# A change to a kernel

A Trainium2 kernel in Tile for eight cores. Each change is traced through the code before it is run; then its result is given, and at the end why.

## The inputs

From the reference program:

~~~python
D_MODEL = 1024
BATCH = 1
SEQ = 256
DEPTH = 2
HEAD_DIM = 64
Q_BLOCK = 128
A_HEADS = 4
A_QK = A_HEADS * 2 * HEAD_DIM
A_V = A_HEADS * 2 * HEAD_DIM
B_HEADS = 8
B_W = B_HEADS * HEAD_DIM
GRID_W = 64
NA_ROWS_MAX = 8
NA_COLS = 16
C_HEADS = 8
C_W = C_HEADS * HEAD_DIM
C_CONFIGS = ((128, 1), (512, 4), (2048, 16))
T5_BUCKETS = 32
T5_MAX_DIST = 1024
T5_HEADS = A_HEADS + C_HEADS
D_FF = 2816
N_BRANCH = 3
IN_SPLITS = [A_QK, A_QK, A_V, B_W, B_W, B_W, C_W, C_W, C_W]
IN_COLS = sum(IN_SPLITS) + N_BRANCH * D_MODEL
EPS = 1e-6
kernel_name = "hybrid_gated_diff_na_dilated_encoder"
_drawn_inputs = setup_float32
def setup_float32(seed: int = 0) -> dict:
    key = jax.random.key(0)
    ks = jax.random.split(key, 26)
    nrm = lambda k, shape, s: jax.random.normal(k, shape, jnp.float32) * s
    gain = lambda k, shape: 1.0 + 0.05 * jax.random.normal(k, shape, jnp.float32)
    D = D_MODEL
    return {
        "x": nrm(ks[0], (BATCH, SEQ, D), 1.0),
        "g_ff1": gain(ks[1], (DEPTH, D)),
        "w1_ff1": nrm(ks[2], (DEPTH, D, D_FF), D ** -0.5),
        "w3_ff1": nrm(ks[3], (DEPTH, D, D_FF), D ** -0.5),
        "w2_ff1": nrm(ks[4], (DEPTH, D_FF, D), D_FF ** -0.5),
        "g_mix": gain(ks[5], (DEPTH, D)),
        "w_in": nrm(ks[6], (DEPTH, D, IN_COLS), D ** -0.5),
        "lam_q1": nrm(ks[7], (DEPTH, HEAD_DIM), 0.1),
        "lam_k1": nrm(ks[8], (DEPTH, HEAD_DIM), 0.1),
        "lam_q2": nrm(ks[9], (DEPTH, HEAD_DIM), 0.1),
        "lam_k2": nrm(ks[10], (DEPTH, HEAD_DIM), 0.1),
        "subln_g": gain(ks[11], (DEPTH, 2 * HEAD_DIM)),
        "na_rpb": nrm(ks[12], (DEPTH, B_HEADS, 2 * NA_ROWS_MAX - 1, 2 * NA_COLS - 1), 0.5),
        "t5_table": nrm(ks[13], (T5_BUCKETS, T5_HEADS), 0.5),
        "w_br_a": nrm(ks[14], (DEPTH, A_V, D), A_V ** -0.5),
        "w_br_b": nrm(ks[15], (DEPTH, B_W, D), B_W ** -0.5),
        "w_br_c": nrm(ks[16], (DEPTH, C_W, D), C_W ** -0.5),
        "w_o": nrm(ks[17], (DEPTH, D, D), D ** -0.5),
        "g_ff2": gain(ks[18], (DEPTH, D)),
        "w1_ff2": nrm(ks[19], (DEPTH, D, D_FF), D ** -0.5),
        "w3_ff2": nrm(ks[20], (DEPTH, D, D_FF), D ** -0.5),
        "w2_ff2": nrm(ks[21], (DEPTH, D_FF, D), D_FF ** -0.5),
        "g_final": gain(ks[22], (D,)),
    }
def setup_float32(seed=0):
    import zlib
    import numpy as np
    out = dict(_drawn_inputs(seed))
    spreads = {}
    factors = {'lam_q2': 5.341}
    for name, (base, spread) in spreads.items():
        noise = np.random.default_rng([zlib.crc32(name.encode()), seed]).standard_normal(out[name].shape)
        drawn = base * np.exp(spread * noise) if base else spread * noise
        out[name] = __import__('jax').numpy.asarray(drawn.astype(out[name].dtype))
    for name, factor in factors.items():
        out[name] = (out[name] * factor).astype(out[name].dtype)
    return out
def setup_inputs():
    return {k: jnp.asarray(v).astype(jnp.bfloat16) for k, v in setup_float32(0).items()}
~~~

## The kernel

This version passes the check below. Parts that the changes do not touch are left out, as marked.

~~~python
import math
from contextlib import ExitStack
import ml_dtypes
import numpy as np
import concourse.bass as bass
from concourse import mybir
BF = mybir.dt.bfloat16
F32 = mybir.dt.float32
I32 = mybir.dt.int32
ALU = mybir.AluOpType
ACT = mybir.ActivationFunctionType
AX = mybir.AxisListType
GROUPS = [list(range(8))]
NEG = -1.0e30
EPS = 1e-6
MAGIC = 1597463007
C2, C1, C0 = (float(c) for c in np.polyfit(*(lambda t: (t, t ** -0.5))(1.0 + 0.0715 * np.cos((np.arange(64) + 0.5) * np.pi / 64)), 2))
# ... lines 18 to 29 stand in the diff
    n = np.abs(rel)
    nf = np.maximum(n, 1).astype(np.float32)
    large = 8 + (np.log(nf / np.float32(8)) / np.float32(math.log(1024 / 8)) * np.float32(8)).astype(np.int32)
    large = np.minimum(large, 15)
    return np.where(rel > 0, 16, 0) + np.where(n < 8, n, large)
def constants():
    parts, at = [], {}
    def put(name, a):
        full = np.zeros((128, a.shape[1]), np.float32)
        full[: a.shape[0]] = a
        at[name] = (sum(p.shape[1] for p in parts), a.shape[1])
        parts.append(full)
    eye = np.eye(128, dtype=np.float32)
    put("eye", eye)
    put("flip", eye[::-1])
# ... lines 45 to 51 stand in the diff
    ok = (kc[None] >= start[:, None]) & (kc[None] < start[:, None] + 16)
    put("keep", ok.astype(np.float32))
    put("drop", np.where(ok, 0.0, NEG).astype(np.float32))
    rel = np.arange(512) - 255
    mult = (np.abs(rel) <= 64) * 1 + (rel % 4 == 0) * 1 + (rel % 16 == 0) * 1
    logc = np.where(mult > 0, np.log(np.maximum(mult, 1)), NEG).astype(np.float32)
    hi = logc.astype(ml_dtypes.bfloat16).astype(np.float32)
    hot = (t5_buckets(rel)[None] == np.arange(32)[:, None]).astype(np.float32)
    hot = np.concatenate([hot, hi[None], (logc - hi)[None]], 0)
    return np.concatenate(parts, 1).astype(ml_dtypes.bfloat16), at, hot.astype(ml_dtypes.bfloat16)
def kernel(tc, ins, outs):
    nc = tc.nc
    out = outs[0]
    V, S, T = nc.vector, nc.scalar, nc.tensor
    table, at, hot_np = constants()
    table_d = nc.inline_tensor(table, name="ctab")
    hot_d = nc.inline_tensor(hot_np, name="chot")
    with ExitStack() as st:
        wp = st.enter_context(tc.sbuf_pool(name="weights", bufs=1))
        ap = st.enter_context(tc.sbuf_pool(name="acts", bufs=1))
        rp = st.enter_context(tc.sbuf_pool(name="rot", bufs=2))
        r1 = st.enter_context(tc.sbuf_pool(name="half", bufs=1))
        pm = st.enter_context(tc.psum_pool(name="pm", bufs=3))
        py = st.enter_context(tc.psum_pool(name="py", bufs=2))
# ... lines 76 to 112 stand in the diff
        qa = ap.tile([128, 2, 128], BF, name="qa")
        qb = ap.tile([128, 2, 128], BF, name="qb")
# ... lines 115 to 165 stand in the diff
        gown = ap.tile([128, 8], BF, name="gown")
        lam_in = ap.tile([128, 2, 4, 64], BF, name="lam_in")
        bias_b = ap.tile([128, 2, 2, 4, 64], BF, name="bias_b")
        bias_a = ap.tile([64, 2, 256], BF, name="bias_a")
        bias_c = ap.tile([128, 2, 2, 256], BF, name="bias_c")
# ... lines 171 to 203 stand in the diff
            r = rp.tile([128, 1], F32, name="rs_r")[0:rows]
            V.tensor_scalar(y.bitcast(I32), v.bitcast(I32), -0.5, float(MAGIC), op0=ALU.mult, op1=ALU.add)
            V.tensor_scalar(t, y, v, y, op0=ALU.mult, op1=ALU.mult)
            V.tensor_scalar(r, t, C2, C1, op0=ALU.mult, op1=ALU.add)
            V.tensor_scalar(r, r, t, C0, op0=ALU.mult, op1=ALU.add)
            return y, r
        def mean_eps(total, n):
            v = rp.tile([128, 1], F32, name="rs_v")
            V.tensor_scalar(v[:], total, 1.0 / n, EPS, op0=ALU.mult, op1=ALU.add)
            return v[:]
        class Norm:
            pass
        def newton(nm, column=False):
            y, t = rsqrt_cols(nm.v)
            nm.dg = rp.tile([128, 128], BF, name="diag")
            V.tensor_scalar(nm.dg[:], const("eye"), y, t, op0=ALU.mult, op1=ALU.mult)
            if column:
                nm.rs = rp.tile([128, 1], F32, name="rs")
                V.tensor_tensor(nm.rs[:], y, t, op=ALU.mult)
        def spread(nm):
            bp = bank(px, "x")
            T.matmul(bp[:, 0:128], ones[:], nm.dg[:], start=True, stop=True)
# ... lines 226 to 262 stand in the diff
        def own_residual():
            V.tensor_copy(gvec[:, 0:7], gown[:, 0:7])
            for scale, e in reye.items():
                V.tensor_scalar(e[:], const("eye"), 1.0 / scale, None, op0=ALU.mult)
            b = bank(px, "x")
            for t in range(2):
                T.matmul(b[:, 128 * t:128 * t + 128], x_own[:, t, :], const("eye"), start=t == 0, stop=t == 1)
            for t in range(2):
                V.tensor_copy(xres[t][:], b[:, 128 * t:128 * t + 128])
        coef = ap.tile([128, 2], F32, name="coef")
        gsub = ap.tile([128, 2], F32, name="gsub")
        def tables():
# ... lines 275 to 281 stand in the diff
                sm = ap.tile([128, 4], F32, name=f"lamsm{l}")
                V.tensor_tensor(pr[:], lam_in[:, l, 0:4:2, :], lam_in[:, l, 1:4:2, :], op=ALU.mult)
                V.reduce_sum(sm[:, 0:2], pr[:], axis=AX.X)
                S.activation(sm[:, 2:4], sm[:, 0:2], ACT.Exp)
                V.memset(coef[:, l:l + 1], 1.0)
# ... lines 287 to 349 stand in the diff
                V.tensor_tensor(s[0:n], bs[c][0:n, 0:256].rearrange("p (a r) -> p a r", a=2), N[t].bc[0:n].unsqueeze(1).to_broadcast([n, 2, 128]), op=ALU.mult)
                th = rp.tile([128, 128], F32, name="th")
                S.activation(th[0:n], s[0:n, 0, :], ACT.Tanh, scale=0.5)
                return n, th, s
            def prod(n, th, s):
                u = rp.tile([128, 128], BF, name="u")
                V.tensor_tensor(u[0:n], s[0:n, 0, :], s[0:n, 1, :], op=ALU.mult)
                return n, th, u
# ... lines 358 to 374 stand in the diff
            for j in range(2):
                up(1, j, k0, 8)
            run("up1")
            a0 = prod(*act(0))
# ... lines 379 to 381 left out
            run("mid")
            a1 = prod(*a1)
            up(2, 1, k0, 8)
            a2 = act(2)
# ... lines 386 to 413 stand in the diff
            b = bank()
            order = (256, 384, 0, 128)
            for i, c0 in enumerate(order):
                for k in range(8):
                    T.matmul(b[:, c0:c0 + 128], w[:, k, c0:c0 + 128], h[:, k, :], start=(i == 0 and k == 0), stop=(i == 3 and k == 7))
            hooks[0]()
            bv = bank()
            for k in range(8):
                T.matmul(bv[:, 0:256], h[:, k, :], w[:, k, 512:768], start=k == 0, stop=k == 7)
            hooks[1]()
            bc, rs = N[t].bc, N[t].rs
            V.tensor_tensor(kt[:, :, 128 * t:128 * t + 128], b[:, 256:512].rearrange("p (a r) -> p a r", a=2), bc[:].unsqueeze(1).to_broadcast([128, 2, 128]), op=ALU.mult)
            par = pidv % 2
            for m in range(2):
                ps = slice(64 * m, 64 * m + 64)
                V.scalar_tensor_tensor(qa[ps, t, 64 * m:64 * m + 64], b[ps, bass.ds(par * 64, 64)], 0.125, bc[ps, bass.ds(par * 64, 64)], op0=ALU.mult, op1=ALU.mult)
            V.scalar_tensor_tensor(qb[0:64, t, :], b[0:64, 128:256], 0.125, bc[0:64], op0=ALU.mult, op1=ALU.mult)
            V.scalar_tensor_tensor(qc[64:128, t, :], b[64:128, 128:256], 0.125, bc[64:128], op0=ALU.mult, op1=ALU.mult)
            S.activation(vt[:, t, 0:192], bv[:, 0:192], ACT.Copy, scale=rs[:, 0:1])
            S.activation(vt[:, t, 320:384], bv[:, 192:256], ACT.Copy, scale=rs[:, 0:1])
        def gates(l, t, hold=False):
            w = W["mix", l][0]
            h = N[t].x
            b = bank()
            def part(n):
                for k in range(8):
                    T.matmul(b[:, 128 * n:128 * n + 128], w[:, k, 768 + 128 * n:896 + 128 * n], h[:, k, :], start=(n == 0 and k == 0), stop=(n == 2 and k == 7 and not hold))
            return b, part
        def warm(b, n, end=False):
            for i in range(n):
                T.matmul(b[:, 384:512], const("eye"), const("eye"), start=False, stop=end and i == n - 1)
        def gates_act(t, b):
            z = r1.tile([128, 3, 128], BF, name=f"z{t}")
            V.tensor_tensor(z[:], b[:, 0:384].rearrange("p (n r) -> p n r", n=3), N[t].bc[:].unsqueeze(1).to_broadcast([128, 3, 128]), op=ALU.mult)
            tg = r1.tile([128, 384], F32, name=f"tg{t}")
# ... lines 449 to 489 left out
                V.tensor_scalar(db[:, i, :], const("eye"), rd[:, i:i + 1], None, op0=ALU.mult)
# ... lines 491 to 509 left out
        def values_a(sa):
            b = bank(px, "x")
            for kh in range(2):
                T.matmul(b[:, 0:128], sa[:, kh, :, :], vt[:, kh, 0:128], start=kh == 0, stop=kh == 1)
            on = rp.tile([128, 128], BF, name="on")
            sq = rp.tile([128, 128], F32, name="sqa")
            ss = rp.tile([128, 1], F32, name="ssa")
            of = rp.tile([128, 128], F32, name="of")
            V.tensor_copy(of[:], b[:, 0:128])
            V.scalar_tensor_tensor(sq[:], of[:], 1.0, of[:], op0=ALU.mult, op1=ALU.mult, accum_out=ss[:])
            nc.gpsimd.tensor_copy(on[:], of[:])
            return on, ss
        def norm_a(l, on, ss):
            y, t = rsqrt_cols(mean_eps(ss[:], 128))
            dg = rp.tile([128, 128], BF, name="dga")
            V.tensor_scalar(dg[:], const("eye"), y, t, op0=ALU.mult, op1=ALU.mult)
            bt = bank(px, "x")
            T.matmul(bt[:, 0:128], on[:], dg[:], start=True, stop=True)
            o = r1.tile([128, 128], BF, name="oa")
            V.tensor_scalar(o[:], bt[:, 0:128], gsub[:, l:l + 1], None, op0=ALU.mult)
            return o
        def merge(l, t, oa, obc, tg):
            _, wa, wb, wc, wo = W["mix", l]
            b = bank()
            for i, w in enumerate((wb, wc)):
                for h in range(8):
                    T.matmul(b[:, 128 + 128 * i:256 + 128 * i], w[:, h, :], obc[:, h, :], start=(i == 0 and h == 0), stop=False)
            for h in range(4):
# ... lines 538 to 571 stand in the diff
            X.scales(1, True)
            tg = [gates_act(0, g0)]
            qkv(l, 1, (lambda: spread(N[1]), lambda: None))
            sa = [scores_a(l, t) for t in range(2)]
# ... lines 576 to 580 left out
            da.append(diag_a(l, inverse(pa[1][1], 1, "a")))
            nb.append(row_max(sb[1], 2, "b"))
            pb = [exps(sb[t], nb[t], 2, "b") for t in range(2)]
            g1, part = gates(l, 1, True)
            part(0)
# ... lines 586 to 589 left out
            part(1)
            db0 = diag_bc(inverse(pb[0][1], 2, "b"))
            on, ss = values_a(sat)
            sb0 = turn_bc(pb[0][0], db0)
            part(2)
            db1 = diag_bc(inverse(pb[1][1], 2, "b"))
            sb1 = turn_bc(pb[1][0], db1)
            warm(g1, 4)
            ob = [values_bc(0, sb0)]
            oa = norm_a(l, on, ss)
# ... lines 600 to 664 stand in the diff
~~~

## The check

Each version is built for the chip and then run in the instruction-level simulator with its race detector on. The run must end, and the outputs must be finite and agree with the reference within bounds. A version can fail by a data race, a semaphore race, a deadlock, NaN or inf, wrong values, a read of memory that it has not written, or a refusal by the build. The simulator fills memory that was never written with NaN and refuses most reads of bytes that still belong to an earlier tile. Tile gives a tile its slot at its first write; tiles of one tag take their slots in the order in which the code first writes them, while other ready work may be reordered; a deadlock over slots is found when the kernel is built.

## Change 1, to the kernel above

~~~diff
--- before.py
+++ after.py
@@ -18,12 +18,11 @@
 CORES = ("core_a", "core_b", "hbm")
 def input_shard_spec():
     cols = (None, None, CORES)
-    rows = (None, CORES, None)
     return {
-        "w1_ff1": cols, "w3_ff1": cols, "w2_ff1": rows,
-        "w1_ff2": cols, "w3_ff2": cols, "w2_ff2": rows,
-        "w_o": rows,
-        "g_mix": (None, CORES), "g_ff2": (None, CORES),
+        "w1_ff1": cols, "w3_ff1": cols, "w2_ff1": cols,
+        "w1_ff2": cols, "w3_ff2": cols, "w2_ff2": cols,
+        "w_o": cols, "w_br_a": cols, "w_br_b": cols, "w_br_c": cols,
+        "g_mix": (None, CORES), "g_ff2": (None, CORES), "g_final": (CORES,),
     }
 def t5_buckets(rel):
     rel = np.asarray(rel)
@@ -45,7 +44,6 @@
     e64 = np.eye(64, dtype=np.float32)
     put("flip2", np.concatenate([e64[::-1], e64[::-1]], 1))
     put("eye2", np.concatenate([e64, e64], 0))
-    put("blk", np.kron(np.eye(16, dtype=np.float32), np.ones((8, 8), np.float32)))
     c = 63 - np.arange(128) % 64
     start = np.clip(c - 8, 0, 48)
     kc = np.arange(64)
@@ -76,37 +74,30 @@
         px = st.enter_context(tc.psum_pool(name="px", bufs=3))
         dp = st.enter_context(tc.tile_pool(name="dram", bufs=1, space=bass.MemoryType.DRAM))
         st.enter_context(tc.manual_schedule())
-        pid = nc.sync.partition_id()
         pidv = nc.vector.partition_id()
         def bank(pool=pm, tag="mm"):
             return pool.tile([128, 512], F32, name=tag)
-        x_nat = [r1.tile([128, 8, 128], BF, name=f"ball{t}")[:].rearrange("p k r -> p (k r)") for t in range(2)]
         grow = ap.tile([1, 1024], BF, name="grow")
         S.dma_start(out=grow[:], in_=ins["g_ff1"][0:1, :])
-        for t in range(2):
-            nc.sync.dma_start(out=x_nat[t], in_=ins["x"][0, 128 * t:128 * t + 128, :])
         ctab = ap.tile([128, table.shape[1]], BF, name="ctab")
         eye = ap.tile([128, 128], BF, name="eye")
         S.dma_start(out=eye[:], in_=table_d[:, 0:128])
-        small = nc.gpsimd.dma_start
-        pidp = nc.gpsimd.partition_id()
         hot = ap.tile([34, 512], BF, name="hot")
         S.dma_start(out=hot[:], in_=hot_d[:, :])
         tab2 = ap.tile([34, 2], BF, name="tab2")
         V.memset(tab2[:, 0:1], 0.0)
         V.memset(tab2[:, 1:2], 1.0)
-        small(out=tab2[0:32, 0:1], in_=ins["t5_table"][:, bass.ds(pidp // 2, 1)])
-        small(out=tab2[0:32, 1:2], in_=ins["t5_table"][:, bass.ds(pidp + 4, 1)])
+        x_nat = [r1.tile([128, 8, 128], BF, name=f"ga{t}0")[:].rearrange("p k r -> p (k r)") for t in range(2)]
         def const(name, p=128):
             if name == "eye":
                 return eye[0:p, :]
             o, n = at[name]
             return ctab[0:p, o:o + n]
         throttled = []
-        def load(dst, src, throttle=True):
+        def load(dst, src, throttle=3):
             i = nc.sync.dma_start(out=dst, in_=src)
-            if throttle and len(throttled) >= 3:
-                tc.add_manual_dep(i.ins, throttled[-3].ins.name, mybir.DependencyInfo(mybir.DependencyClass.Sync, mybir.DependencyReason.DATA), reason="few loads in flight")
+            if throttle and len(throttled) >= throttle:
+                tc.add_manual_dep(i.ins, throttled[-throttle].ins.name, mybir.DependencyInfo(mybir.DependencyClass.Sync, mybir.DependencyReason.DATA), reason="few loads in flight")
             throttled.append(i)
             return i
         W = {}
@@ -115,51 +106,60 @@
         qc = ap.tile([128, 2, 128], BF, name="qc")
         vt = ap.tile([128, 2, 384], BF, name="vt")
         kt = ap.tile([128, 2, 256], BF, name="kt")
-        sel = ap.tile([128, 1024], BF, name="sel")
         wbc = [[wp.tile([128, 8, 128], BF, name=f"{z}{l}") for z in ("wb", "wc")] for l in range(2)]
         ones = ap.tile([128, 128], BF, name="ones")
         V.memset(ones[:], 1.0)
-        for z in (qa[:], qb[:], qc[:], vt[:], sel[:]):
+        for z in (qa[:], qb[:], qc[:], vt[:]):
             V.memset(z, 0.0)
-        for l in range(2):
-            V.memset(wbc[l][0][64:128, :, :], 0.0)
-            V.memset(wbc[l][1][0:64, :, :], 0.0)
         def load_ff(name, l, first=False):
             w1 = wp.tile([128, 8, 352], BF, name=f"w1_{name}{l}")
             w3 = wp.tile([128, 8, 352], BF, name=f"w3_{name}{l}")
-            w2 = wp.tile([128, 3, 1024], BF, name=f"w2_{name}{l}")
+            w2 = wp.tile([128, 8, 3, 128], BF, name=f"w2_{name}{l}")
             s1 = ins[f"w1_{name}"][l].rearrange("(k p) f -> p k f", p=128)
             s3 = ins[f"w3_{name}"][l].rearrange("(k p) f -> p k f", p=128)
+            if first:
+                nc.sync.dma_start(out=x_nat[0], in_=ins["x"][0, 0:128, :])
             for q in range(2):
                 ks = slice(4 * q, 4 * q + 4)
-                load(w1[:, ks, :], s1[:, ks, :], not first)
-                load(w3[:, ks, :], s3[:, ks, :], not first)
-            s2 = ins[f"w2_{name}"][l]
-            load(w2[:, 0:2, :], s2[0:256, :].rearrange("(c p) d -> p c d", p=128), not first)
-            load(w2[0:96, 2, :], s2[256:352, :], not first)
+                load(w1[:, ks, :], s1[:, ks, :], 0 if first else 2)
+                load(w3[:, ks, :], s3[:, ks, :], 0 if first else 2)
+            if first:
+                nc.sync.dma_start(out=x_nat[1], in_=ins["x"][0, 128:256, :])
+            s2 = ins[f"w2_{name}"][l].rearrange("(r q) d -> r q d", r=8)
+            for h in range(2):
+                rs = slice(4 * h, 4 * h + 4)
+                load(w2[:, rs, 0:2, :].rearrange("p r c d -> p r (c d)"), s2[rs, 0:256, :].rearrange("r (p c) d -> p r (c d)", c=2), 0 if first else 2)
+            load(w2[0:96, :, 2, :], s2[:, 256:352, :].rearrange("r p d -> p r d"), 0 if first else 2)
             W[name, l] = (w1, w3, w2)
         def load_mix(l):
             w = wp.tile([128, 8, 1152], BF, name=f"win{l}")
             src = ins["w_in"][l].rearrange("(k p) c -> p k c", p=128)
             wv = w[:, :, 0:768].rearrange("p k (t c) -> p k t c", t=3)
             ha = pid // 2
+            few = 3 if l == 0 else 2
+            def halves(dst, s):
+                for q in range(2):
+                    load(dst[:, 4 * q:4 * q + 4], s[:, 4 * q:4 * q + 4], few)
             for t in (1, 0, 2):
-                load(wv[:, :, t, 0:128], src[:, :, bass.ds(ha * 128 + 512 * t, 128)])
-                load(wv[:, :, t, 128:192], src[:, :, bass.ds(pid * 64 + 1536 + 512 * t, 64)])
-                load(wv[:, :, t, 192:256], src[:, :, bass.ds(pid * 64 + 3072 + 512 * t, 64)])
+                halves(wv[:, :, t, 0:128], src[:, :, bass.ds(ha * 128 + 512 * t, 128)])
+                load(wv[:, :, t, 128:192], src[:, :, bass.ds(pid * 64 + 1536 + 512 * t, 64)], few)
+                load(wv[:, :, t, 192:256], src[:, :, bass.ds(pid * 64 + 3072 + 512 * t, 64)], few)
+                if l == 0 and t == 0:
+                    bias_loads()
+            for n in range(3):
+                halves(w[:, :, 768 + 128 * n:896 + 128 * n], src[:, :, bass.ds(pid * 128 + 4608 + 1024 * n, 128)])
             if l == 0:
-                bias_loads()
-            for n in range(3):
-                load(w[:, :, 768 + 128 * n:896 + 128 * n], src[:, :, bass.ds(pid * 128 + 4608 + 1024 * n, 128)])
+                lambda_loads()
             wa = wp.tile([128, 4, 128], BF, name=f"wa{l}")
             wb, wc = wbc[l]
-            load(wb[0:64, :, :], ins["w_br_b"][l, :, bass.ds(pid * 128, 128)].rearrange("(h p) d -> p h d", p=64))
-            load(wc[64:128, :, :], ins["w_br_c"][l, :, bass.ds(pid * 128, 128)].rearrange("(h p) d -> p h d", p=64))
-            load(wa[:], ins["w_br_a"][l, :, bass.ds(pid * 128, 128)].rearrange("(h p) d -> p h d", p=128))
-            wo = wp.tile([128, 1024], BF, name=f"wo{l}")
-            load(wo[:], ins["w_o"][l])
+            load(wb[0:64, :, :], ins["w_br_b"][l].rearrange("(h p) d -> p h d", p=64), 2)
+            load(wc[64:128, :, :], ins["w_br_c"][l].rearrange("(h p) d -> p h d", p=64), 2)
+            load(wa[:], ins["w_br_a"][l].rearrange("(h p) d -> p h d", p=128), 2)
+            wo = wp.tile([128, 8, 128], BF, name=f"wo{l}")
+            halves(wo[:], ins["w_o"][l].rearrange("(r p) d -> p r d", p=128))
             W["mix", l] = (w, wa, wb, wc, wo)
         load_ff("ff1", 0, first=True)
+        pid = nc.sync.partition_id()
         fhl = ap.tile([2, 2, 512], BF, name="fhl")
         fd = dp.tile([4, 512], BF, name="fd")
         x_own = ap.tile([128, 2, 128], BF, name="x_own")
@@ -171,33 +171,34 @@
         gfin = ap.tile([128, 128], BF, name="gfin")
         GI = {("mix", 0): 0, ("mix", 1): 1, ("ff2", 0): 2, ("ff2", 1): 3, ("ff1", 1): 4}
         def own_loads():
-            small(out=gown[:, 4:5], in_=ins["g_ff1"][1, bass.ds(pidp * 128, 128)].unsqueeze(1))
-            small(out=x_own[:], in_=ins["x"][0, :, bass.ds(pidp * 128, 128)].rearrange("(t p) d -> p t d", p=128))
+            q = nc.sync.dma_start
+            q(out=gown[:, 0:2], in_=ins["g_mix"][:, :].rearrange("l p -> p l"))
+            q(out=gown[:, 4:5], in_=ins["g_ff1"][1, bass.ds(pid * 128, 128)].unsqueeze(1))
+            q(out=x_own[:], in_=ins["x"][0, :, bass.ds(pid * 128, 128)].rearrange("(t p) d -> p t d", p=128))
+            q(out=gown[:, 2:4], in_=ins["g_ff2"][:, :].rearrange("l p -> p l"))
+            q(out=gown[:, 5:7], in_=ins["subln_g"][:, :].rearrange("l p -> p l"))
+            q(out=tab2[0:32, 0:1], in_=ins["t5_table"][:, bass.ds(pid // 2, 1)])
+            q(out=tab2[0:32, 1:2], in_=ins["t5_table"][:, bass.ds(pid + 4, 1)])
+        def bias_loads():
+            q = nc.sync.dma_start
+            q(out=fd[:].rearrange("(a b) f -> a b f", a=2), in_=fhl[:])
+            q(out=ctab[:], in_=table_d[:, :])
             rpb = ins["na_rpb"]
             for half in range(2):
                 for P in range(2):
-                    src = rpb[0].flatten()[bass.ds(pidp * 465 + (6 - 2 * half + P) * 31 - 48, 1)]
+                    src = rpb[0].flatten()[bass.ds(pid * 465 + (6 - 2 * half + P) * 31 - 48, 1)]
                     for l in range(2):
-                        small(out=bias_b[64 * P:64 * P + 64, l, half, :, :], in_=bass.AP(tensor=src.tensor, offset=src.offset + 3720 * l, ap=[[1, 64], [31, 4], [1, 64]]))
-        def gain_loads():
-            q = nc.sync.dma_start
-            q(out=gown[:, 0:2], in_=ins["g_mix"][:, :].rearrange("l p -> p l"))
-            q(out=gown[:, 2:4], in_=ins["g_ff2"][:, :].rearrange("l p -> p l"))
-            q(out=gown[:, 5:7], in_=ins["subln_g"][:, :].rearrange("l p -> p l"))
-            q(out=fd[:].rearrange("(a b) f -> a b f", a=2), in_=fhl[:])
-            src = fd[0:1, bass.ds((1 - pidp % 2) * 64, 256)]
-            small(out=bias_a[:], in_=bass.AP(tensor=src.tensor, offset=src.offset, ap=[[1, 64], [128, 2], [1, 256]]))
-        def bias_loads():
-            nc.sync.dma_start(out=ctab[:], in_=table_d[:, :])
+                        q(out=bias_b[64 * P:64 * P + 64, l, half, :, :], in_=bass.AP(tensor=src.tensor, offset=src.offset + 3720 * l, ap=[[1, 64], [31, 4], [1, 64]]))
+            src = fd[0:1, bass.ds((1 - pid % 2) * 64, 256)]
+            q(out=bias_a[:], in_=bass.AP(tensor=src.tensor, offset=src.offset, ap=[[1, 64], [128, 2], [1, 256]]))
             fda = fd[:]
             for b in range(2):
-                nc.sync.dma_start(out=bias_c[:, :, b, :], in_=bass.AP(tensor=fda.tensor, offset=fda.offset + (2 + b) * 512, ap=[[1, 128], [128, 2], [1, 256]]))
+                q(out=bias_c[:, :, b, :], in_=bass.AP(tensor=fda.tensor, offset=fda.offset + (2 + b) * 512, ap=[[1, 128], [128, 2], [1, 256]]))
         def lambda_loads():
             for i, nm in enumerate(("lam_q1", "lam_k1", "lam_q2", "lam_k2")):
                 nc.sync.dma_start(out=lam_in[:, :, i, :], in_=ins[nm][:, :].partition_broadcast(128))
         def final_loads():
-            gf = ins["g_final"]
-            nc.sync.dma_start(out=gfin[:], in_=bass.AP(tensor=gf[:].tensor, offset=gf[:].offset, ap=[[0, 16], [128, 8], [1, 128]]))
+            nc.sync.dma_start(out=gfin[:], in_=ins["g_final"][:].partition_broadcast(128))
         def rsqrt_cols(v, rows=128):
             y = rp.tile([128, 1], F32, name="rs_y")[0:rows]
             t = rp.tile([128, 1], F32, name="rs_t")[0:rows]
@@ -226,37 +227,36 @@
             nm.bc = rp.tile([128, 128], F32, name="bc")
             S.copy(nm.bc[:], bp[:, 0:128])
         N = [Norm(), Norm()]
-        gb = [bank(py, "y"), bank(py, "y")]
-        for q in range(2):
-            T.matmul(gb[q][:], ones[0:1, :], grow[:, 512 * q:512 * q + 512], start=True, stop=True)
+        gcol = ap.tile([128, 8], F32, name="gcol")
+        def first_gain():
+            b = bank(px, "x")
+            for k in range(8):
+                T.matmul(b[:, k:k + 1], grow[0:1, 128 * k:128 * k + 128], ones[0:1, 0:1], start=k == 0, stop=k == 7)
+            V.tensor_copy(gcol[:], b[:, 0:8])
         def first(t):
             h = rp.tile([128, 8, 128], BF, name=f"xall{t}")
-            xg0 = rp.tile([128, 8, 128], BF, name=f"ya{t}")[:].rearrange("p k r -> p (k r)")
             for q in range(2):
-                V.tensor_tensor(xg0[:, 512 * q:512 * q + 512], x_nat[t][:, 512 * q:512 * q + 512], gb[q][:], op=ALU.mult)
-                b = bank(px, "x")
+                b = bank(py, "y")
                 for k in range(4):
-                    T.matmul(b[:, 128 * k:128 * k + 128], xg0[:, 512 * q + 128 * k:512 * q + 128 * k + 128], const("eye"), start=k == 0, stop=k == 3)
-                S.copy(h[:, 4 * q:4 * q + 4, :].rearrange("p k r -> p (k r)"), b[:])
+                    T.matmul(b[:, 128 * k:128 * k + 128], x_nat[t][:, 512 * q + 128 * k:512 * q + 128 * k + 128], const("eye"), start=k == 0, stop=k == 3)
+                V.tensor_tensor(h[:, 4 * q:4 * q + 4, :], b[:].rearrange("p (k r) -> p k r", k=4), gcol[:, 4 * q:4 * q + 4].unsqueeze(2).to_broadcast([128, 4, 128]), op=ALU.mult)
             N[t].x = h
             ssq = rp.tile([128, 1], F32, name="ssq")
-            junk = r1.tile([128, 8, 128], BF, name=f"y{t}")[:].rearrange("p k r -> p (k r)")
+            junk = r1.tile([128, 8, 128], BF, name=f"ga{t}1")[:].rearrange("p k r -> p (k r)")
             S.activation(junk, x_nat[t], ACT.Square, accum_out=ssq[:])
             N[t].v = mean_eps(ssq[:], 1024)
+        def positions():
+            fps = bank(px, "x")
+            T.matmul(fps[0:2, :], tab2[:], hot[:], start=True, stop=True)
+            V.tensor_copy(fhl[:, 0, :], fps[0:2, :])
+            V.tensor_tensor(fhl[:, 1, :], fps[0:2, :], fhl[:, 0, :], op=ALU.subtract)
         own_loads()
+        first_gain()
         first(0)
-        fps = bank(px, "x")
-        T.matmul(fps[0:2, :], tab2[:], hot[:], start=True, stop=True)
-        V.tensor_copy(fhl[:, 0, :], fps[0:2, :])
-        V.tensor_tensor(fhl[:, 1, :], fps[0:2, :], fhl[:, 0, :], op=ALU.subtract)
-        gain_loads()
-        load_mix(0)
-        lambda_loads()
-        load_ff("ff2", 0)
-        load_ff("ff1", 1)
-        load_mix(1)
-        load_ff("ff2", 1)
-        final_loads()
+        for l in range(2):
+            V.memset(wbc[l][0][64:128, :, :], 0.0)
+            V.memset(wbc[l][1][0:64, :, :], 0.0)
+        FC = (128, 128, 96)
         xres = [ap.tile([128, 128], F32, name=f"xres{t}") for t in range(2)]
         gvec = ap.tile([128, 8], F32, name="gvec")
         reye = {scale: ap.tile([128, 128], F32, name=f"reye{int(1 / scale)}") for scale in (0.25, 0.5)}
@@ -275,7 +275,6 @@
             bb = bias_b[:].rearrange("p l h r k -> p (l h r) k")
             V.tensor_tensor(bb, bb, const("keep").unsqueeze(1).to_broadcast([128, 16, 64]), op=ALU.mult)
             V.tensor_tensor(bb, bb, const("drop").unsqueeze(1).to_broadcast([128, 16, 64]), op=ALU.add)
-            V.tensor_scalar(sel[:, bass.ds(pidv * 128, 128)], const("eye"), 4.0, None, op0=ALU.mult)
             for l in range(2):
                 lam_init = 0.8 - 0.6 * math.exp(-0.3 * l)
                 pr = ap.tile([128, 2, 64], F32, name=f"lampr{l}")
@@ -287,63 +286,90 @@
                 V.tensor_scalar(coef[64:128, l:l + 1], sm[64:128, 3:4], sm[64:128, 2:3], -lam_init, op0=ALU.subtract, op1=ALU.add)
                 V.tensor_scalar(gsub[:, l:l + 1], gvec[:, 5 + l:6 + l], 1.0 - lam_init, None, op0=ALU.mult)
         class Exchange:
-            def __init__(self, scale, gcol):
-                self.scale, self.gcol = scale, gcol
-                self.sg = rp.tile([128, 1], F32, name="sg")
-                V.tensor_scalar(self.sg[:], gvec[:, gcol:gcol + 1], scale, None, op0=ALU.mult)
-                self.ya = [rp.tile([128, 8, 128], BF, name=f"ya{t}") for t in range(2)]
+            def __init__(self, scale, gcol, weights, base=0, sizes=FC):
+                self.scale, self.gcol, self.weights, self.sizes = scale, gcol, weights, sizes
+                self.ga = [[r1.tile([128, 8, 128], BF, name=f"ga{t}{base + c}") for c in range(len(sizes))] for t in range(2)]
                 self.xall = [rp.tile([128, 8, 128], BF, name=f"xall{t}") for t in range(2)]
                 self.sall = [rp.tile([128, 8, 1], F32, name=f"sall{t}") for t in range(2)]
-                outs = [z[:] for t in range(2) for z in (self.ya[t], self.xall[t], self.sall[t])]
-                self.ctx = tc.collective(replica_groups=GROUPS, shared_outs=outs, sems=6)
+                outs = [z[:] for t in range(2) for z in (*self.ga[t], self.xall[t], self.sall[t])]
+                self.ctx = tc.collective(replica_groups=GROUPS, shared_outs=outs, sems=len(outs))
                 self.cc = self.ctx.__enter__()
-            def send(self, t, y):
-                cc = self.cc
-                inc = cc.remote_dma_broadcast_einops(self.ya[t][:], y[:], remote_sem=cc.sems[t], rearrange="R p S f -> S p R f")
-                cc.wait_inc(cc.sems[t], inc, acquire=[self.ya[t][:]])
-            def sum(self, t):
-                cc = self.cc
-                b = bank(px, "x")
-                T.matmul(b[:, 0:128], reye[self.scale][:], xres[t][:], start=True, stop=False)
+                self.used = 0
+                self.b = [None, None]
+            def gather(self, dst, src, n=128):
+                inc = self.cc.remote_dma_broadcast_einops(dst[0:n], src[0:n], remote_sem=self.cc.sems[self.used], repeat="R p f -> S p R f")
+                self.cc.wait_inc(self.cc.sems[self.used], inc, acquire=[dst[0:n]])
+                self.used += 1
+            def send(self, t, c, g):
+                self.gather(self.ga[t][c], g, self.sizes[c])
+            def residual(self, t):
+                self.b[t] = bank(px, "x")
+                if self.gcol is None:
+                    T.matmul(self.b[t][:, 0:128], xres[t][:], reye[self.scale][:], start=True, stop=False)
+                else:
+                    T.matmul(self.b[t][:, 0:128], reye[self.scale][:], xres[t][:], start=True, stop=False)
+            def add(self, t, c):
+                n = self.sizes[c]
                 for r in range(8):
-                    T.matmul(b[:, 0:128], const("eye"), self.ya[t][:, r, :], start=False, stop=r == 7)
+                    w, g = self.weights(r, c), self.ga[t][c][0:n, r, :]
+                    if self.gcol is None:
+                        w, g = g, w
+                    T.matmul(self.b[t][:, 0:128], w, g, start=False, stop=(c == len(self.sizes) - 1 and r == 7))
+            def emit(self, t):
+                b = self.b[t]
                 xg = r1.tile([128, 128], BF, name=f"xg{t}")
-                V.tensor_scalar(xg[:], b[:, 0:128], self.sg[:, 0:1], None, op0=ALU.mult)
+                sg = rp.tile([128, 1], F32, name="sg")
+                V.tensor_scalar(sg[:], gvec[:, self.gcol:self.gcol + 1], self.scale, None, op0=ALU.mult)
+                V.tensor_scalar(xg[:], b[:, 0:128], sg[:, 0:1], None, op0=ALU.mult)
                 sq = r1.tile([128, 128], BF, name=f"sq{t}")
                 S.activation(sq[:], b[:, 0:128], ACT.Square, scale=self.scale)
-                inc = cc.remote_dma_broadcast_einops(self.xall[t][:], xg[:], remote_sem=cc.sems[2 + t], repeat="R p f -> S p R f")
-                cc.wait_inc(cc.sems[2 + t], inc, acquire=[self.xall[t][:]])
+                self.gather(self.xall[t], xg)
                 N[t] = Norm()
                 N[t].x, N[t].sq, N[t].b = self.xall[t], sq, b
             def keep(self, t):
                 V.tensor_scalar(xres[t][:], N[t].b[:, 0:128], self.scale, None, op0=ALU.mult)
             def stat(self, t):
-                cc = self.cc
                 sp = bank(px, "x")
                 T.matmul(sp[:, 0:1], N[t].sq[:], ones[:, 0:1], start=True, stop=True)
                 ss = r1.tile([128, 1], F32, name=f"ss{t}")
                 V.tensor_copy(ss[:], sp[:, 0:1])
-                inc = cc.remote_dma_broadcast_einops(self.sall[t][:], ss[:], remote_sem=cc.sems[4 + t], repeat="R p f -> S p R f")
-                cc.wait_inc(cc.sems[4 + t], inc, acquire=[self.sall[t][:]])
+                self.gather(self.sall[t], ss)
             def close(self):
                 self.ctx.__exit__(None, None, None)
-            def scales(self, t, column=False):
+            def variance(self, t):
                 j = rp.tile([128, 8], F32, name="rs_j")
                 v = rp.tile([128, 1], F32, name="rs_v")
                 V.tensor_scalar(j[:], self.sall[t][:, :, 0], 1.0 / 1024, EPS / 8, op0=ALU.mult, op1=ALU.add, accum_out=v[:])
-                N[t].v = v[:]
+                return v[:]
+            def scales(self, t, column=False):
+                N[t].v = self.variance(t)
                 newton(N[t], column)
-        FC = (128, 128, 96)
-        def ff(name, l, t, hooks={}, last=False, kparts=1):
+            def sums(self, column=False):
+                last = len(self.sizes) - 1
+                for t in range(2):
+                    self.residual(t)
+                for c in range(last + 1):
+                    self.add(0, c)
+                self.emit(0)
+                for c in range(last):
+                    self.add(1, c)
+                self.stat(0)
+                self.add(1, last)
+                self.emit(1)
+                self.keep(0)
+                self.stat(1)
+                self.keep(1)
+                self.scales(0, column)
+        def ff(name, l, t, X, hooks={}, kparts=1):
             run = lambda k: [f() for f in hooks.get(k, ())]
-            w1, w3, w2 = W[name, l]
+            w1, w3, _ = W[name, l]
             h = N[t].x
             bs = [bank() for c in range(3)]
-            gs = []
             def up(c, j, k0, k1):
                 n = FC[c]
+                cols = slice(256, 352) if c == 2 else bass.ds(c, 128, step=2)
                 for k in range(k0, k1):
-                    T.matmul(bs[c][0:n, 128 * j:128 * j + 128], (w1, w3)[j][:, k, 128 * c:128 * c + n], h[:, k, :], start=(k == 0 and j == 0), stop=(k == 7 and j == 1))
+                    T.matmul(bs[c][0:n, 128 * j:128 * j + 128], (w1, w3)[j][:, k, cols], h[:, k, :], start=(k == 0 and j == 0), stop=(k == 7 and j == 1))
             def act(c):
                 n = FC[c]
                 s = rp.tile([128, 2, 128], BF, name="s")
@@ -358,17 +384,13 @@
             def gate(c, n, th, u):
                 g = rp.tile([128, 128], BF, name=f"g{c}")
                 V.scalar_tensor_tensor(g[0:n], th[0:n], 1.0, u[0:n], op0=ALU.add, op1=ALU.mult)
-                gs.append(g)
+                X.send(t, c, g)
             if kparts > 1:
                 for c in range(3):
                     for j in range(2):
                         up(c, j, 0, 4)
                 run("part")
             k0 = 0 if kparts == 1 else 4
-            ys = [bank(py, "y"), bank(py, "y")]
-            if last:
-                xb = rp.tile([128, 128], BF, name="xb")
-                S.copy(xb[:], xres[t][:])
             for j in range(2):
                 up(0, j, k0, 8)
             run("up0")
@@ -386,28 +408,6 @@
             gate(1, *a1)
             gate(2, *prod(*a2))
             run("up2")
-            def down(c):
-                if last:
-                    for q in range(2):
-                        T.matmul(ys[q][:], gs[c][0:FC[c], :], w2[0:FC[c], c, 512 * q:512 * q + 512], start=False, stop=c == 2)
-                    return
-                for j in range(8):
-                    T.matmul(ys[j // 4][:, 128 * (j % 4):128 * (j % 4) + 128], w2[0:FC[c], c, 128 * j:128 * j + 128], gs[c][0:FC[c], :], start=(c == 0 and j % 4 == 0), stop=(c == 2 and j % 4 == 3))
-            if last:
-                for q in range(2):
-                    T.matmul(ys[q][:], xb[:], sel[:, 512 * q:512 * q + 512], start=True, stop=False)
-            down(0)
-            run("down0")
-            down(1)
-            down(2)
-            y = evac_y(ys, t)
-            run("down")
-            return y
-        def evac_y(ys, t, both=False):
-            y = r1.tile([128, 8, 128], BF, name=f"y{t}")
-            S.copy(y[:, 0:4, :].rearrange("p k r -> p (k r)"), ys[0][:])
-            (V.tensor_copy if both else S.copy)(y[:, 4:8, :].rearrange("p k r -> p (k r)"), ys[1][:])
-            return y
         def qkv(l, t, hooks):
             w = W["mix", l][0]
             h = N[t].x
@@ -538,34 +538,35 @@
                 T.matmul(b[:, 0:128], wa[:, h, :], oa[:, 2 * h:2 * h + 2, 64 * t:64 * t + 64], start=False, stop=h == 3)
             gm = rp.tile([128, 384], F32, name="gm")
             m1 = rp.tile([128, 128], F32, name="m1")
-            m = rp.tile([128, 128], BF, name="m")
+            m = r1.tile([128, 128], BF, name=f"m{t}")
             V.scalar_tensor_tensor(gm[:, 128:384], tg[:, 128:384], 1.0, b[:, 128:384], op0=ALU.add, op1=ALU.mult)
             V.scalar_tensor_tensor(gm[:, 0:128], tg[:, 0:128], 1.0, b[:, 0:128], op0=ALU.add, op1=ALU.mult)
             V.tensor_tensor(m1[:], gm[:, 128:256], gm[:, 256:384], op=ALU.add)
             V.tensor_tensor(m[:], m1[:], gm[:, 0:128], op=ALU.add)
-            yield
-            ys = [bank(py, "y"), bank(py, "y")]
-            for j in range(8):
-                T.matmul(ys[j // 4][:, 128 * (j % 4):128 * (j % 4) + 128], wo[:, 128 * j:128 * j + 128], m[:], start=j % 4 == 0, stop=j % 4 == 3)
-            yield evac_y(ys, t, True)
-        def ff_stage(name, l, pend, gcol, nxt, summed=False):
+            return m
+        def ff_stage(name, l, pend, gcol, column=False):
+            w2 = W[name, l][2]
+            if pend is not None:
+                pend.close()
+            X = Exchange(0.25, gcol, lambda r, c: w2[0:FC[c], r, c, :])
             if pend is None:
-                hooks = {"part": [lambda: (first(1), own_residual(), newton(N[0]))], "up1": [lambda: spread(N[0])], "down": [lambda: newton(N[1])]}
-            elif summed:
-                hooks = {"up1": [lambda: spread(N[0])]}
+                ff(name, l, 0, X, {"part": [lambda: newton(N[0])], "up0": [lambda: spread(N[0])], "mid": [lambda: first(1)], "up2": [lambda: newton(N[1])]}, kparts=2)
+                ff(name, l, 1, X, {"up1": [lambda: spread(N[1])], "up2": [own_residual, positions, bulk_loads]})
             else:
-                hooks = {"up1": [lambda: spread(N[0])], "mid": [lambda: pend.sum(1)], "up2": [lambda: pend.keep(1)], "down0": [lambda: pend.stat(1)], "down": [lambda: pend.scales(1)]}
-            y = ff(name, l, 0, hooks, kparts=1 if pend else 2)
-            if pend:
-                pend.close()
-            X = Exchange(0.25, gcol)
-            X.send(0, y)
-            hooks = {"up1": [lambda: spread(N[1])], "mid": [lambda: X.sum(0)], "up2": [lambda: X.keep(0)], "down0": [lambda: X.stat(0)], "down": [lambda: X.scales(0, nxt)]}
-            y = ff(name, l, 1, hooks)
-            X.send(1, y)
+                ff(name, l, 0, X, {"up1": [lambda: spread(N[0])], "up2": [lambda: pend.scales(1)]})
+                ff(name, l, 1, X, {"up1": [lambda: spread(N[1])]})
+            if gcol is not None:
+                X.sums(column)
             return X
+        def bulk_loads():
+            load_mix(0)
+            load_ff("ff2", 0)
+            load_ff("ff1", 1)
+            load_mix(1)
+            load_ff("ff2", 1)
+            final_loads()
         def mix_stage(l, X):
-            qkv(l, 0, (lambda: (X.sum(1), spread(N[0])), lambda: (X.stat(1), X.keep(1), X.close())))
+            qkv(l, 0, (lambda: spread(N[0]), X.close))
             g0, part = gates(l, 0)
             for n in range(3):
                 part(n)
@@ -600,65 +601,45 @@
             ob.append(values_bc(1, sb1))
             warm(g1, 10, True)
             tg.append(gates_act(1, g1))
-            oall = r1.tile([128, 8, 128], BF, name="oall")
-            ball = [r1.tile([128, 8, 128], BF, name=f"ball{t}") for t in range(2)]
+            ball = [r1.tile([128, 8, 128], BF, name=f"ga{t}0") for t in range(2)]
+            oall = r1.tile([128, 8, 128], BF, name="ga02")
             with tc.collective(replica_groups=GROUPS, shared_outs=[oall[:], ball[0][:], ball[1][:]], sems=3) as cc:
                 for i, (dst, src) in enumerate(((ball[0], ob[0]), (oall, oa), (ball[1], ob[1]))):
                     inc = cc.remote_dma_broadcast_einops(dst[:], src[:], remote_sem=cc.sems[i], repeat="R p f -> S p R f")
                     cc.wait_inc(cc.sems[i], inc, acquire=[dst[:]])
-            X = Exchange(0.5, GI["ff2", l])
-            ms = [merge(l, t, oall, ball[t], tg[t]) for t in range(2)]
-            for m in ms:
-                next(m)
+            wo = W["mix", l][4]
+            X = Exchange(0.5, GI["ff2", l], lambda r, c: wo[:, r, :], 1, (128,))
             for t in range(2):
-                X.send(t, next(ms[t]))
-            for t in range(2):
-                X.sum(t)
-            for t in range(2):
-                X.stat(t)
-                X.keep(t)
-            for t in range(2):
-                X.scales(t)
+                X.send(t, 0, merge(l, t, oall, ball[t], tg[t]))
+            X.sums()
             return X
         X = ff_stage("ff1", 0, None, GI["mix", 0], True)
         tables()
         X = mix_stage(0, X)
-        X = ff_stage("ff2", 0, X, GI["ff1", 1], False, summed=True)
+        X = ff_stage("ff2", 0, X, GI["ff1", 1])
         X = ff_stage("ff1", 1, X, GI["mix", 1], True)
         X = mix_stage(1, X)
-        fya = [rp.tile([128, 8, 128], BF, name=f"ya{t}") for t in range(2)]
-        fall = [rp.tile([128, 8, 128], BF, name=f"xall{t}") for t in range(2)]
+        X = ff_stage("ff2", 1, X, None)
+        def finish(t):
+            X.residual(t)
+            for c in range(3):
+                X.add(t, c)
+            b = X.b[t]
+            xf = r1.tile([128, 128], BF, name=f"xg{t}")
+            fq = r1.tile([128, 128], BF, name=f"sq{t}")
+            fs = r1.tile([128, 1], F32, name=f"ss{t}")
+            V.scalar_tensor_tensor(xf[:], b[:, 0:128], 0.25, gfin[:], op0=ALU.mult, op1=ALU.mult)
+            S.activation(fq[:], b[:, 0:128], ACT.Square, scale=0.25, accum_out=fs[:])
+            X.gather(X.xall[t], xf)
+            X.gather(X.sall[t], fs)
+        def store(t):
+            y, r = rsqrt_cols(X.variance(t))
+            fo = r1.tile([128, 8, 128], BF, name=f"fo{t}")
+            for q in range(2):
+                V.tensor_scalar(fo[:, 4 * q:4 * q + 4, :], X.xall[t][:, 4 * q:4 * q + 4, :], y, r, op0=ALU.mult, op1=ALU.mult)
+                nc.sync.dma_start(out=out[0, 128 * t:128 * t + 128, 512 * q:512 * q + 512], in_=fo[:, 4 * q:4 * q + 4, :].rearrange("p k r -> p (k r)"))
+        finish(0)
+        finish(1)
         X.close()
-        ysend = [ff("ff2", 1, 0, {"up1": [lambda: spread(N[0])]}, last=True)]
-        with tc.collective(replica_groups=GROUPS, shared_outs=[z[:] for z in fya + fall], sems=4) as cc:
-            def send(t):
-                inc = cc.remote_dma_broadcast_einops(fya[t][:], ysend[t][:], remote_sem=cc.sems[t], rearrange="R (S p) c f -> S (p c) R f")
-                cc.wait_inc(cc.sems[t], inc, acquire=[fya[t][:]])
-            def finish(t):
-                b = bank(px, "x")
-                for r in range(8):
-                    T.matmul(b[:, 0:128], const("eye"), fya[t][:, r, :], start=r == 0, stop=r == 7)
-                fq = rp.tile([128, 128], BF, name="fq")
-                fs = rp.tile([128, 1], F32, name="fs")
-                S.activation(fq[:], b[:, 0:128], ACT.Square, scale=0.25, accum_out=fs[:])
-                fsb = rp.tile([128, 1], BF, name="fsb")
-                V.tensor_copy(fsb[:], fs[:])
-                fr = rp.tile([128, 1], BF, name="fr")
-                V.tensor_tensor(fr[:], fs[:], fsb[:], op=ALU.subtract)
-                sp = bank(px, "x")
-                T.matmul(sp[:, 0:1], const("blk"), fsb[:], start=True, stop=False)
-                T.matmul(sp[:, 0:1], const("blk"), fr[:], start=False, stop=True)
-                xf = rp.tile([128, 128], F32, name="xf")
-                V.scalar_tensor_tensor(xf[:], b[:, 0:128], 0.25, gfin[:], op0=ALU.mult, op1=ALU.mult)
-                y, r = rsqrt_cols(mean_eps(sp[:, 0:1], 1024))
-                fo = rp.tile([128, 128], BF, name="fo")
-                V.tensor_scalar(fo[:], xf[:], y, r, op0=ALU.mult, op1=ALU.mult)
-                inc = cc.remote_dma_broadcast_einops(fall[t][:], fo[:], remote_sem=cc.sems[2 + t], repeat="R p f -> S p R f")
-                cc.wait_inc(cc.sems[2 + t], inc, acquire=[fall[t][:]])
-            send(0)
-            ysend.append(ff("ff2", 1, 1, {"up1": [lambda: spread(N[1])], "up2": [lambda: finish(0)]}, last=True))
-            send(1)
-            finish(1)
         for t in range(2):
-            dst = out[0, 128 * t:128 * t + 128, :].rearrange("(r p) (c f) -> (p c) r f", r=8, c=8)
-            nc.sync.dma_start(out=dst, in_=fall[t][:])
+            store(t)
~~~

### Trace

**Step 1. The hunks, in order.**
- Shard spec: `w2_*`, `w_o`, `w_br_*` become column shards; `g_final` is sharded.
- Constants: `blk` is dropped.
- Setup: `pid` is read later; `x_nat` moves to tags `ga00`/`ga10`; `load` takes a throttle count.
- Weights: `w2` becomes `[128,8,3,128]`, `wo` becomes `[128,8,128]`; `sel` goes.
- Small loads move to the sync queue.
- `first` applies `gcol` after the transpose; junk uses `ga{t}1`.
- `Exchange` gathers activations into `ga{t}{c}`, then multiplies by full-row weights.
- `ff` sends each gate; `down` and `evac_y` go.
- `merge` returns `m`; oall and ball use `ga02`, `ga00`, `ga10`.
- The ending uses `finish` and `store`.

**Step 2. Do the hidden features agree between `w1`/`w3` and `w2`?** `s2` is `[2816,128]` viewed as `[8,352,128]`. `"r (p c) d -> p r (c d)"` with c=2 puts row 2p+c of core r at `w2[p, r, c, :]`. In `up`, `bass.ds(c, 128, step=2)` takes columns c, c+2, ..., c+254. For c=0 partition 0 is feature 0 and partition 127 is 254; for c=1 they are 1 and 255. Chunk 2 is `slice(256, 352)` against `s2[:, 256:352, :]`, 96 rows. The merged `(c d)` has strides 128 and 1 on both sides, so it is contiguous. Rows 96 to 127 of chunk 2 are never loaded, and `w2[0:FC[c], r, c, :]` never reads them. The layouts agree.

**Step 3. The sums.** For an ordinary stage, `add` computes `w.T @ g`: w is `[n,128 out]`, g `[n,128 tokens]`, giving `[out, tokens]`; `reye.T @ xres` has that layout too. With `gcol is None` the operands swap, giving `[tokens, out]`, and `xres.T @ reye` gives the transpose of xres. The group opens once in `residual` with start=True and closes at c=last, r=7. That is 24 adds in ff, 8 in mix. Each group owns a bank, so another group's start flag cannot clear its bits.

**Step 4. Does `px` with three buffers run out in `sums`?** Both residuals take banks, `stat(0)` the third. `V.tensor_copy(ss[:], sp[:, 0:1])` frees the third. `stat(1)` asks for one after `keep(0)`, which is the last read of bank 0. The later `spread` has freed banks. No wait points forward.

**Step 5. Are `gvec` and xres written before their reads?** `sg` used to be computed in the constructor; now it is in `emit`. In the first stage `own_residual` runs in "up2" of the second `ff`, and `X.sums` follows, so `gvec`, `reye` and `xres` precede `residual` and `emit`. `gown[:, 0:7]` is filled in `own_loads`: 0:2, 4, 2:4, 5:7, every column.

**Step 6. `first_gain`.** Each matmul has lhsT `[1,128]`, rhs `[1,1]`, output `[128,1]` in column k. Only k=0 starts. The Trainium skill's PSUM page says a start clears the bits of the whole bank in the written quadrants, and a later write without it overwrites where the bit is clear. Columns 1 to 7 therefore overwrite. `gcol[:, 4q:4q+4]` is the gain of features 128k+p, the order of the transposed `b`. The multiply has one PSUM operand and one SBUF operand.

**Step 7. Position and bias loads.** `positions` reads `tab2`, whose columns are set by memset, then by the two DMAs in `own_loads`. It writes `fhl`; `bulk_loads` comes after it in the same hook list, so `fhl` to `fd` to `bias_a`/`bias_c` is in order. `ctab` is loaded there, and `tables()` is called after the stage. Until then only `eye` is used, which is its own tile. `pid` is bound before `own_loads`. Throttle dependencies name earlier loads on the same queue, never later ones.

**Step 8. Norm order.** In the first stage `newton(N[0])` is in "part" and `spread(N[0])` in "up0", before `act(0)`. `first(1)` sits in "mid", `newton(N[1])` in "up2", and `spread(N[1])` in the second call. Later stages: `sums` ends with `scales(0, column)`; `pend.scales(1)` runs in "up2"; mix calls `X.scales(1, True)`, so `rs` exists for both tiles.

**Step 9. Slots of the single-buffer `ga` tags.** In the first stage `X = Exchange(...)` is built before `ff`, yet `first(1)` runs later and reads `x_nat[1]` (`ga10`) and writes junk (`ga11`). Could the exchange's `ga11` hold the slot first, so junk waits for `add(1,1)`, which itself needs N[1]? That cycle would be a deadlock if entering the collective were a write of its shared outs. The check says a slot is given at first write. The printed writes of X's `ga10` and `ga11` are in `send(1, 0)` and `send(1, 1)`, in the second `ff`, after `first(1)`. By that order `x_nat[1]` and junk come first and are released. What `__enter__` does with `shared_outs` is not printed, and the Trainium skill does not say; this stays a risk.

**Step 10. Later stages.** `pend.close()` precedes the next Exchange. Mix uses `ga00`, `ga10`, `ga02` for ball and oall after `X.close`, and base 1 gives `ga01`, `ga11`. The ff sums read all of the older tiles before that. The next ff stage reuses `ga00` after `merge` has read ball. xall and `sall` have two buffers: the live one and the new one. Semaphores: 10 in ff (6+2+2), 6 in mix (2+2+2); `used` reaches exactly those counts.

**Step 11. Mix output.** m holds features 128·pid of the merged vector. `wo[:, r, :]` holds rows 128r+p of `w_o`, so gathered slot r matches. `sizes=(128,)` makes c=0 the last chunk, and in `sums` `self.add(1, last)` follows an empty loop.

**Step 12. The ending.** `b` is `[tokens, 128 own features]`; `gfin` broadcasts the own shard of `g_final`. `fs` is the partial square sum; eight land in `sall`. `store` multiplies by `y, r` and writes `(k r)` to columns 512q to 512q+511, core order k. This gives the right values.

**Step 13. Space.** Removed: `sel` 2 KiB, ya 8, y 4, ball 4, oall 2. Added: ga 12, fo 4. The sum shrinks.

**Step 14. Forecast.** Layouts, groups and order close. The riskiest new access is junk in `ga11` while the exchange is open; `X.send(t, c, g)` as the later first write closes it. A pass is expected, with a slot deadlock as the alternative.

Verdict before the run: it passes the check (chance of passing: 72 in 100).

### Result

The version deadlocked.

~~~text
concourse.bass_interp.DeadlockException: Deadlock detected!
Tile ga10_221 (needed by I-229, InstRemoteDMABroadcastHostgenTriggerAnt from kernel.py::296) is waiting for a slot of tag 'ga10' (without tag= or offset=, a tile's tag is its name) of pool 'half' (bufs=1); all of that tag's slots are held by ga10_132.
If the tiles on a line above must be live at the same time, raise bufs= for their tag or give some of them another tag.
Core 0, ins I-230, InstRegisterAlu from kernel.py::296 deadlocked waiting for instruction I-229, InstRemoteDMABroadcastHostgenTriggerAnt from kernel.py::296 to start in instruction I-230
Core 0, ins I-303, InstRemoteDMABroadcastHostgenTriggerAnt from kernel.py::300 deadlocked waiting for instruction I-229, InstRemoteDMABroadcastHostgenTriggerAnt from kernel.py::296 to complete in instruction I-303
Core 0, ins I-303, InstRemoteDMABroadcastHostgenTriggerAnt from kernel.py::300 deadlocked waiting for instruction I-230, InstRegisterAlu from kernel.py::296 to start in instruction I-303
Core 0, ins I-304, InstRemoteWaitInc from kernel.py::301 deadlocked waiting for instruction I-303, InstRemoteDMABroadcastHostgenTriggerAnt from kernel.py::300 to complete in instruction I-304
Core 0, ins I-304, InstRemoteWaitInc from kernel.py::301 deadlocked waiting for instruction I-229, InstRemoteDMABroadcastHostgenTriggerAnt from kernel.py::296 to start in instruction I-304
Core 0, ins I-311, InstTensorTensor from kernel.py::242 deadlocked waiting for instruction I-229, InstRemoteDMABroadcastHostgenTriggerAnt from kernel.py::296 to start in instruction I-311
Core 0, ins I-317, InstTensorTensor from kernel.py::242 deadlocked waiting for instruction I-311, InstTensorTensor from kernel.py::242 to start in instruction I-317
Core 0, ins I-317, InstTensorTensor from kernel.py::242 deadlocked waiting for instruction I-229, InstRemoteDMABroadcastHostgenTriggerAnt from kernel.py::296 to start in instruction I-317
[cut]
~~~

## Trying a fix

Step 9 names this cycle: `ga10_132` is `x_nat[1]`, `ga10_221` is the new `X.ga[1][0]`, and I-229 is `__enter__` (line 296), so entering claims shared outs before the "mid" hook's `first(1)`. `junk` in `ga11` repeats the slip. Tags `fo0` and `fo1`, idle until `store`, take both.

~~~diff
--- before.py
+++ after.py
@@ -88,5 +88,5 @@
         V.memset(tab2[:, 0:1], 0.0)
         V.memset(tab2[:, 1:2], 1.0)
-        x_nat = [r1.tile([128, 8, 128], BF, name=f"ga{t}0")[:].rearrange("p k r -> p (k r)") for t in range(2)]
+        x_nat = [r1.tile([128, 8, 128], BF, name=("ga00", "fo1")[t])[:].rearrange("p k r -> p (k r)") for t in range(2)]
         def const(name, p=128):
             if name == "eye":
@@ -243,5 +243,5 @@
             N[t].x = h
             ssq = rp.tile([128, 1], F32, name="ssq")
-            junk = r1.tile([128, 8, 128], BF, name=f"ga{t}1")[:].rearrange("p k r -> p (k r)")
+            junk = r1.tile([128, 8, 128], BF, name=("ga01", "fo0")[t])[:].rearrange("p k r -> p (k r)")
             S.activation(junk, x_nat[t], ACT.Square, accum_out=ssq[:])
             N[t].v = mean_eps(ssq[:], 1024)
~~~

At the first entry only `ga00` and `ga01` of the `ga` tags have older tiles, and `first(0)` has already used both. `xall1` has two slots, for the shared tile and for `first(1)`. The `fo` tags exist at the same size, so space does not grow, and `store` comes long after. Later exchanges claim only tiles whose last reads precede them. A race or a second fault behind the deadlock is the remaining risk; a pass is the likelier outcome. Chance of passing: 71 in 100.

The patched version passed the check.

The run confirms that freeing `ga10` and `ga11` for the entry ends the deadlock; the patched version was not run on a chip. The patch cures the fault for the check, keeps `first(1)` in "mid" and gives up nothing. Its two hunks were not run apart. "Step 9 names this cycle" is loose: the cycle written there runs through `ga11` and `add(1,1)`, and the reported one through `ga10`.

## Why change 1 failed

Entering a collective claims the slots of its `shared_outs`; the message shows this for one tile, and the code hands over the whole list. A single-buffer tag in that list must be free, or freed by work that does not wait for the entry. By the printed order, `junk` stands behind the exchange's own `ga11`, so the `Square` activation that reads `x_nat[1]` cannot run before the entry; the printed part of the message does not reach that wait. Before the change, `Exchange` came after the first `ff`, and the tags were `ball{t}` and `y{t}`, outside its outs.

On a chip. The build stops while the instructions are being ordered, so no program exists and nothing reaches a chip.

The trace in hindsight. Step 9 came closest and then let go. It wrote out a cycle through `ga11`, `add(1,1)` and N[1], which holds if entry claims the outs, but not the reported one, in which `x_nat[1]` keeps the entry itself from starting. It argued against the risk with "The printed writes of X's `ga10` and `ga11` are in `send(1, 0)` and `send(1, 1)`", taking the gathers as the first use of the tiles. Its conclusion that `x_nat[1]` and junk "come first and are released" is false: the entry claims `ga11` before junk does, and waits for `x_nat[1]`. Step 14 repeats the error when it says that `X.send(t, c, g)` closes the risk.

The printed code gave the warning: `tc.collective(replica_groups=GROUPS, shared_outs=outs, sems=len(outs))` receives all outs and `__enter__()` follows at once, while `first(1)` runs later on `ga10` and `ga11` with `bufs=1`. The move of `Exchange` ahead of `ff` was not compared with the old order, where `first(1)` in "part" came before it.

Recounted, the 24 and 8 adds of step 3 and the 10 and 6 semaphores of step 10 hold. The slot deadlock that step 14 names as the alternative is the kind of fault reported, and the patched version lacks it.

To carry over. When a collective's entry is moved earlier, or its `shared_outs` take over tags of other tiles, treat the entry itself as claiming every shared out. Check that no single-buffer tag among them is held by a tile whose last use waits for the entry, for instance because that use needs another of those tags. A reader that is traced after the entry is the place to look, and is harmless where it can run before the entry.
